# A change to a kernel

A Trainium2 kernel in Tile for eight cores. Each change is traced through the code before it is run; then its result is given, and at the end why.

## The inputs

From the reference program:

~~~python
D_MODEL = 1024
BATCH = 1
SEQ = 1024
DEPTH = 2
S5_WIDTH = D_MODEL // 2
S5_GROUP = 16
S5_GROUPS = S5_WIDTH // S5_GROUP
S5_STATE = 64
DT_MIN = 0.001
DT_MAX = 0.1
HEAD_DIM = 64
N_Q_HEADS = 8
N_KV_HEADS = 2
Q_PER_KV = N_Q_HEADS // N_KV_HEADS
ATT_WIDTH = N_Q_HEADS * HEAD_DIM
KV_WIDTH = N_KV_HEADS * HEAD_DIM
WINDOW = 128
BLOCK = 128
NUM_BUCKETS = 32
MAX_DISTANCE = 128
D_FF = ((8 * D_MODEL // 3 + 255) // 256) * 256
RMS_EPS = 1e-6
NEG_INF = -1e30
IN_WIDTH = S5_WIDTH + ATT_WIDTH + 2 * KV_WIDTH + 2 * D_MODEL
kernel_name = "hybrid_s5_swa_gated_encoder"
_drawn_inputs = setup_float32
def setup_float32(seed: int = 0) -> dict:
    key = jax.random.key(0)
    ks = jax.random.split(key, 24)
    f32 = jnp.float32
    nrm = lambda k, shape, s: jax.random.normal(k, shape, f32) * s
    G, P, H = S5_GROUPS, S5_STATE, S5_GROUP
    lam_im = jnp.broadcast_to(math.pi * jnp.arange(P, dtype=f32), (DEPTH, 2, G, P))
    return {
        "x": jax.random.normal(ks[0], (BATCH, SEQ, D_MODEL), f32),
        "norm1_g": 1.0 + nrm(ks[1], (DEPTH, D_MODEL), 0.02),
        "norm2_g": 1.0 + nrm(ks[2], (DEPTH, D_MODEL), 0.02),
        "final_g": 1.0 + nrm(ks[3], (D_MODEL,), 0.02),
        "w_in": nrm(ks[4], (DEPTH, D_MODEL, IN_WIDTH), D_MODEL ** -0.5),
        "s5_lambda_re": -0.5 + nrm(ks[5], (DEPTH, 2, G, P), 0.01),
        "s5_lambda_im": lam_im + nrm(ks[6], (DEPTH, 2, G, P), 0.01),
        "s5_log_dt": jax.random.uniform(ks[7], (DEPTH, 2, G), f32, math.log(DT_MIN), math.log(DT_MAX)),
        "s5_b_re": nrm(ks[8], (DEPTH, 2, G, P, H), (2 * H) ** -0.5),
        "s5_b_im": nrm(ks[9], (DEPTH, 2, G, P, H), (2 * H) ** -0.5),
        "s5_c_re": nrm(ks[10], (DEPTH, 2, G, H, P), P ** -0.5),
        "s5_c_im": nrm(ks[11], (DEPTH, 2, G, H, P), P ** -0.5),
        "s5_d": nrm(ks[12], (DEPTH, S5_WIDTH), 1.0),
        "s5_w_glu": nrm(ks[13], (DEPTH, S5_WIDTH, S5_WIDTH), S5_WIDTH ** -0.5),
        "attn_sink": nrm(ks[14], (DEPTH, N_Q_HEADS), 0.1),
        "rel_bias": nrm(ks[15], (NUM_BUCKETS, N_Q_HEADS), 0.1),
        "w_branch_a": nrm(ks[16], (DEPTH, S5_WIDTH, D_MODEL), S5_WIDTH ** -0.5),
        "w_branch_b": nrm(ks[17], (DEPTH, ATT_WIDTH, D_MODEL), ATT_WIDTH ** -0.5),
        "w_out": nrm(ks[18], (DEPTH, D_MODEL, D_MODEL), D_MODEL ** -0.5),
        "ffn_w_gate": nrm(ks[19], (DEPTH, D_MODEL, D_FF), D_MODEL ** -0.5),
        "ffn_w_up": nrm(ks[20], (DEPTH, D_MODEL, D_FF), D_MODEL ** -0.5),
        "ffn_w_down": nrm(ks[21], (DEPTH, D_FF, D_MODEL), D_FF ** -0.5),
    }
def setup_float32(seed=0):
    import zlib
    import numpy as np
    out = dict(_drawn_inputs(seed))
    spreads = {}
    factors = {'norm1_g': 7.339,
     'norm2_g': 2.683,
     'final_g': 3.003,
     's5_lambda_re': 8.0,
     'attn_sink': 8.0,
     'rel_bias': 7.718}
    for name, (base, spread) in spreads.items():
        noise = np.random.default_rng([zlib.crc32(name.encode()), seed]).standard_normal(out[name].shape)
        drawn = base * np.exp(spread * noise) if base else spread * noise
        out[name] = __import__('jax').numpy.asarray(drawn.astype(out[name].dtype))
    for name, factor in factors.items():
        out[name] = (out[name] * factor).astype(out[name].dtype)
    return out
def setup_inputs():
    return {k: jnp.asarray(v).astype(jnp.bfloat16) for k, v in setup_float32(0).items()}
~~~

## The kernel

This version passes the check below. Parts that the changes do not touch are left out, as marked.

~~~python
import math
import ml_dtypes
import numpy as np
import concourse.bass as bass
import concourse.tile as tile
from concourse import mybir
from concourse.masks import make_identity
ALL = ("core_a", "core_b", "hbm")
G8 = [list(range(8))]
BF = mybir.dt.bfloat16
FP = mybir.dt.float16
F32 = mybir.dt.float32
ALU = mybir.AluOpType
AF = mybir.ActivationFunctionType
AX = mybir.AxisListType
MAGIC = 12582912.0
TWO_PI = 6.2831850
FFW = [128, 128, 96]
FFC = [8, 8, 6]
PIECES = ((0, 1), (1, 1), (2, 2), (4, 2), (6, 2))
def input_shard_spec():
    return {
        "x": (None, ALL, None),
        "s5_lambda_re": (None, None, ALL, None),
        "s5_lambda_im": (None, None, ALL, None),
        "s5_log_dt": (None, None, ALL),
        "s5_b_re": (None, None, ALL, None, None),
        "s5_b_im": (None, None, ALL, None, None),
        "s5_c_re": (None, None, ALL, None, None),
        "s5_c_im": (None, None, ALL, None, None),
        "s5_d": (None, ALL),
        "attn_sink": (None, ALL),
        "rel_bias": (None, ALL),
        "ffn_w_gate": (None, None, ALL),
        "ffn_w_up": (None, None, ALL),
    }
def t5_bucket_np(rel):
    half = 16
    max_exact = 8
    ret = np.where(rel > 0, half, 0)
    n = np.abs(rel)
    nf = np.maximum(n, 1).astype(np.float32)
    large = max_exact + (
        np.log(nf / np.float32(max_exact)).astype(np.float32)
        / np.float32(math.log(128 / max_exact))
        * np.float32(half - max_exact)
    ).astype(np.int32)
    large = np.minimum(large, half - 1)
    return ret + np.where(n < max_exact, n, large)
def const_tables():
    rel = np.arange(512) - 255
    bucket = t5_bucket_np(rel)
    oh = np.zeros((33, 512), np.float32)
    for i, r in enumerate(rel):
        if abs(r) <= 128:
            oh[bucket[i], i] = 1.0
        else:
            oh[32, i] = -1e30
    perm = np.zeros((128, 128), np.float32)
    for p in range(128):
        perm[127 - p, p] = 1.0
    kk = np.zeros((128, 2, 40), np.float32)
    kk[:, 0, :8] = np.arange(7, -1, -1)
    kk[:, 1, :8] = np.arange(8)
    kk[:, 0, 8:16] = np.arange(1, 9)
    kk[:, 1, 8:16] = np.arange(8, 0, -1)
    kk[:, :, 16:32] = 8 * np.arange(16)
    kk[:, :, 32:] = 128 * np.arange(8)
    kj = kk.reshape(128, 80)
    rep = np.tile(np.eye(16, dtype=np.float32), (1, 8))
    return oh.astype(ml_dtypes.bfloat16), rep.astype(ml_dtypes.bfloat16), perm.astype(ml_dtypes.bfloat16), np.ascontiguousarray(kj)
def kernel(tc, ins, outs):
    nc = tc.nc
    out = outs[0]
    if len(out.shape) == 3:
        out = out[0]
    V, S, PE, GP, SY = nc.vector, nc.scalar, nc.tensor, nc.gpsimd, nc.sync
    oh_d, rep_d, perm_d, kj_d = [nc.inline_tensor(a, name=f"c_{i}") for i, a in enumerate(const_tables())]
    fscr = nc.dram_tensor("fscr", [512], BF, kind="Internal")
    fl = "p a b -> p (a b)"
    from contextlib import ExitStack
    with ExitStack() as es:
        es.enter_context(nc.allow_non_contiguous_dma(reason="small parameter loads"))
        es.enter_context(nc.allow_low_precision(reason="16-bit activations"))
        cst = es.enter_context(tc.sbuf_pool(name="cst", bufs=1))
        wp = es.enter_context(tc.sbuf_pool(name="wp", bufs=6))
        w2 = es.enter_context(tc.sbuf_pool(name="w2", bufs=1))
        act = es.enter_context(tc.sbuf_pool(name="act", bufs=1))
        tmp = es.enter_context(tc.sbuf_pool(name="tmp", bufs=1))
        pm = es.enter_context(tc.psum_pool(name="pm", bufs=4))
        pst = es.enter_context(tc.psum_pool(name="pst", bufs=3))
        ppo = es.enter_context(tc.psum_pool(name="ppo", bufs=1))
        def mm_t():
            return pm.tile([128, 512], F32, name="mm", tag="mm")
        def sm_t(dt=F32):
            return pst.tile([128, 512], dt, name="sm", tag="sm")
        def po_t(dt=F32):
            return ppo.tile([128, 512], dt, name="po", tag="po")
        chain = []
        depth = [4]
        DEP = mybir.DependencyInfo(mybir.DependencyClass.Sync, mybir.DependencyReason.DATA)
        def wload(out_ap, in_ap, gate=None):
            d = SY.dma_start(out=out_ap, in_=in_ap)
            if gate is not None:
                tc.add_manual_dep(d.ins, gate.ins.name, DEP, reason="weight stream window")
            if len(chain) >= depth[0]:
                tc.add_manual_dep(d.ins, chain[-depth[0]].ins.name,
                                  mybir.DependencyInfo(mybir.DependencyClass.Sync, mybir.DependencyReason.DATA),
                                  reason="weight stream depth")
            chain.append(d)
        def slot(shape):
            return wp.tile(shape, BF, name="wslot", tag="w")
        def load_w1(L):
            w = {}
            win = ins["w_in"][L].rearrange("(k p) n -> p k n", p=128)
            uvg = slot([128, 7168])
            uv = uvg[:, 0:5120].rearrange("p (k n) -> p k n", k=8)
            glr = uvg[:, 5120:7168].rearrange("p (c n) -> p c n", c=4)
            for kh in range(4):
                ks = slice(kh * 2, kh * 2 + 2)
                wload(uv[:, ks, 0:512], win[:, ks, 0:512])
            wload(uv[:, :, 512:640], win[:, :, 1152:1280])
            qk = slot([128, 8, 640])
            for kh in range(4):
                ks = slice(kh * 2, kh * 2 + 2)
                wload(qk[:, ks, :], win[:, ks, 512:1152])
            w["uv"], w["qk"], w["glr"] = uv, qk, glr
            return w
        def load_g(L, w, gate=None):
            win = ins["w_in"][L].rearrange("(k p) n -> p k n", p=128)
            for ab in range(2):
                g = slot([128, 8, 1024])
                for mh in range(2):
                    for kh in range(4):
                        ks = slice(kh * 2, kh * 2 + 2)
                        c0 = 1280 + ab * 1024 + mh * 512
                        wload(g[:, ks, mh * 512:mh * 512 + 512], win[:, ks, c0:c0 + 512], gate)
                        gate = None
                w["g%d" % ab] = g
            wload(w["glr"], ins["s5_w_glu"][L].rearrange("(p c) n -> p c n", c=4))
        def load_w2(L, w):
            ab_ = slot([128, 2, 4, 1024])
            for i, n in enumerate(("w_branch_a", "w_branch_b")):
                for hp in range(4):
                    ps_ = slice(hp * 32, hp * 32 + 32)
                    wload(ab_[ps_, i], ins[n][L].rearrange("(p c) n -> p c n", c=4)[ps_])
            w["ab"] = ab_
            w["out"] = slot([128, 8, 1024])
            for k in range(8):
                wload(w["out"][:, k], ins["w_out"][L].rearrange("(k p) n -> p k n", p=128)[:, k])
# ... lines 151 to 162 left out
        def prep_q(w, engs, i0=0):
            if i0 == 0:
                w["wq"] = act.tile([128, 8, 4, 2, 64], BF, name="wq", tag="hx1")
            wq = w["wq"]
            for i, e in enumerate(engs, i0):
                ks = slice(i * 4, i * 4 + 4)
                for hh in range(2):
                    e(wq[:, ks, :, hh, :], w["qk"][:, ks, hh * 256:hh * 256 + 256].rearrange("p k (t d) -> p k t d", t=4))
        qsrc = act.tile([128, 8, 2, 128], FP, name="qsrc")
        V.memset(qsrc[:], 0.0)
        ident = cst.tile([128, 128], BF, name="ident")
        make_identity(nc, ident[:])
        x_sb = act.tile([128, 1024], BF, name="x_sb", tag="fin")
        SY.dma_start(out=x_sb[:], in_=ins["x"][0])
        grow = cst.tile([40, 128], BF, name="grow")
        S.dma_start(out=grow[0:16, :], in_=ins["norm1_g"].rearrange("l (k p) -> (l k) p", p=128))
        prow = cst.tile([8, 3, 128], BF, name="prow")
        lrow = cst.tile([8, 2], BF, name="lrow")
        kj = cst.tile([128, 80], F32, name="kj")
        GP.dma_start(out=kj[:], in_=kj_d[:, :])
        GP.dma_start(out=grow[16:32, :], in_=ins["norm2_g"].rearrange("l (k p) -> (l k) p", p=128))
        GP.dma_start(out=grow[32:40, :], in_=ins["final_g"].rearrange("(k p) -> k p", p=128))
        W = load_w1(0)
        csb = cst.tile([128, 2, 2, 64], BF, name="csb")
        for i, n in enumerate(("s5_c_re", "s5_c_im")):
            GP.dma_start(out=csb[:, i], in_=ins[n].rearrange("l d g h p -> (d g h) l p"))
        oh = act.tile([33, 512], BF, name="oh", tag="th")
        GP.dma_start(out=oh[:], in_=oh_d[:, :])
        rb = cst.tile([33, 1], BF, name="rb")
        GP.dma_start(out=rb[0:32, :], in_=ins["rel_bias"][:, :])
        V.memset(rb[32:33, :], 1.0)
        drow = cst.tile([16, 8], BF, name="drow")
        GP.dma_start(out=drow[:], in_=ins["s5_d"].rearrange("l (g h) -> h (l g)", h=16))
        rep = cst.tile([16, 128], BF, name="rep")
        GP.dma_start(out=rep[:], in_=rep_d[:, :])
        perm = cst.tile([128, 128], BF, name="perm")
        GP.dma_start(out=perm[:], in_=perm_d[:, :])
        sink = cst.tile([128, 2], BF, name="sink")
        GP.dma_start(out=sink[:], in_=ins["attn_sink"].rearrange("l o -> o l").to_broadcast([128, 2]))
        bsb = cst.tile([128, 2, 8, 16], BF, name="bsb")
        for i, n in enumerate(("s5_b_re", "s5_b_im")):
            GP.dma_start(out=bsb[:, i], in_=ins[n].rearrange("l d (q s) p h -> (s p) (l d q) h", s=2))
        ones = cst.tile([128, 128], BF, name="ones")
        V.memset(ones[:], 1.0 / 1024)
        eps = cst.tile([128, 1], F32, name="eps")
        V.memset(eps[:], 1e-6)
        hpi = cst.tile([128, 1], F32, name="hpi")
        V.memset(hpi[:], math.pi / 2)
        spad = act.tile([128, 2, 4, 132], BF, name="spad")
        GP.memset(spad[:], 0.0)
        identh = cst.tile([128, 128], FP, name="identh")
        dmy = cst.tile([128, 4], F32, name="dmy")
        gains_f = cst.tile([128, 40], F32, name="gains_f")
        GOFF = (0, 16, 8, 24, 32)
        hT = act.tile([128, 8, 128], F32, name="hT")
        sm = cst.tile([128, 16, 8], F32, name="s5small")
        dt, lrdt, tn, den, t0, t1, cre, cim, m8 = [sm[:, i, :] for i in range(9)]
        a1r, a1i, nr = sm[:, 10, :], sm[:, 11, :], sm[:, 12, :]
        parf = cst.tile([128, 3, 8], F32, name="parf")
        lr, li = parf[:, 0, :], parf[:, 1, :]
        ex = cst.tile([128, 8, 16], F32, name="ex")
        pw = cst.tile([128, 4, 8, 40], F32, name="pw")
        ph, tt, cs_, sn_ = [pw[:, i] for i in range(4)]
        kkap = kj[:].rearrange("p (d k) -> p d k", d=2)
        cT = cst.tile([128, 2, 8, 16], BF, name="cT")
        cTn = cst.tile([128, 8, 16], BF, name="cTn")
        cz = cst.tile([128, 2, 8, 2, 16], BF, name="cz")
        GP.memset(cz[:], 0.0)
        dcolf = cst.tile([128, 2, 4], F32, name="dcolf")
        apr = cst.tile([128, 8, 16], F32, name="apr")
        api = cst.tile([128, 8, 16], F32, name="api")
        bb = cst.tile([128, 2, 8, 16], BF, name="bb")
        bt = cst.tile([128, 2, 8, 16], F32, name="bt")
        br = act.tile([128, 384], BF, name="br", tag="ya")
        bias_t = [cst.tile([128, 386], BF, name=f"bias{l_}") for l_ in range(2)]
        def warm(n, early=False):
            w_ = po_t()
            q_ = (qsrc if early else spad)[:].rearrange("p a b c -> p (a b c)")
            for _ in range(n):
                PE.matmul(w_[:], q_[:, 0:128], q_[:, 0:512], start=True, stop=True)
        def table(fn, ap):
            S.activation(dmy[:, 0:1], ap, fn, scale=0.0)
        def frac(dst, src, tmp_ap):
            V.tensor_scalar(tmp_ap, src, scalar1=MAGIC, scalar2=MAGIC, op0=ALU.add, op1=ALU.subtract)
            V.tensor_tensor(dst, src, tmp_ap, ALU.subtract)
        class Rms:
            def __init__(self, gi):
                self.gi = gi
                self.sq = act.tile([128, 8, 128], BF, name="sq", tag="t6")
                self.hg = act.tile([128, 8, 128], F32, name="hg")
                self.ps = sm_t()
            def ew(self, h_):
                ks = slice(h_ * 4, h_ * 4 + 4)
                S.activation(self.sq[:, ks].rearrange(fl), hT[:, ks].rearrange(fl), AF.Square)
            def gain(self, h_):
                ks = slice(h_ * 4, h_ * 4 + 4)
                g0 = GOFF[self.gi] + h_ * 4
                V.tensor_tensor(self.hg[:, ks], hT[:, ks], gains_f[:, g0:g0 + 4].unsqueeze(2).to_broadcast([128, 4, 128]), ALU.mult)
            def stat(self, h_):
                for k in range(h_ * 4, h_ * 4 + 4):
                    PE.matmul(self.ps[:, 0:128], ones[:], self.sq[:, k, :], start=(k == 0), stop=(k == 7))
            def root(self):
                rt = tmp.tile([128, 128], F32, name="rt")
                rs = tmp.tile([128, 128], F32, name="rs")
                S.activation(rt[:], self.ps[:, 0:128], AF.Sqrt, bias=eps[:])
                V.reciprocal(rs[:], rt[:])
                self.rt, self.rs = rt, rs
            def norm(self):
                hn = act.tile([128, 8, 128], FP, name="hn")
                for h_ in range(4):
                    ks = slice(h_ * 2, h_ * 2 + 2)
                    V.tensor_tensor(hn[:, ks], self.hg[:, ks], self.rs[:].unsqueeze(1).to_broadcast([128, 2, 128]), ALU.mult)
                self.hn = hn
                return hn
            def low(self):
                hlo = act.tile([128, 8, 128], FP, name="hlo")
                for h_ in range(2):
                    ks = slice(h_ * 4, h_ * 4 + 4)
                    V.tensor_tensor(self.hg[:, ks], self.hg[:, ks], self.rs[:].unsqueeze(1).to_broadcast([128, 4, 128]), ALU.mult)
                    V.tensor_tensor(hlo[:, ks], self.hg[:, ks], self.hn[:, ks], ALU.subtract)
                return hlo
        class Link:
            def __init__(self, bufs):
                self.cm = tc.collective(replica_groups=G8, shared_outs=bufs, sems=len(bufs))
                self.cc = self.cm.__enter__()
                self.free = list(self.cc.sems)
            def put(self, dst, src, **kw):
                sem = self.free.pop(0)
                self.cc.remote_dma_broadcast_einops(dst, src, remote_sem=sem, **kw)
                self.cc.wait_inc(sem, 16, acquire=[dst])
            def close(self):
                self.cm.__exit__(None, None, None)
        def link_a(P):
            qkr = act.tile([128, 2, 2048], FP, name="qkr", tag="hx0")
            P["qr"] = qkr[:, 0, :].rearrange("p (r i f) -> p r i f", r=8, i=2)
            P["kr"] = qkr[:, 1, :].rearrange("p (i r f) -> p i r f", r=8, i=2)
            P["v"] = act.tile([128, 8, 64], FP, name="v_sb")
            P["ur"] = act.tile([128, 8, 64], FP, name="ur")
            P["z"] = act.tile([128, 4, 128], FP, name="zall")
            P["y"] = act.tile([128, 4, 128], FP, name="yall")
            P["link"] = Link([P["ur"][:], P["kr"], P["v"][:], P["qr"], P["z"][:], P["y"][:]])
        def link_b():
            hx = [act.tile([128, 4, 8, 128], FP, name=f"hx{i}") for i in range(2)]
            ffr = [act.tile([128, FFC[j], 128], FP, name=f"ffr{j}", tag=("zy", "yo", "t4")[j]) for j in range(3)]
            hxo = [hx[a // 4][:, a % 4:a % 4 + n] for a, n in PIECES]
            return hx, hxo, ffr, Link(hxo + [f[:] for f in ffr])
        def proj_u(W, P):
            hn, uv = P["hn"], W["uv"]
            pu = mm_t()
            for k in range(8):
                PE.matmul(pu[:], hn[:, k, :], uv[:, k, 0:512], start=(k == 0), stop=(k == 7))
            us = act.tile([128, 8, 64], FP, name="us")
            P["us"] = S.copy(us[:].rearrange(fl), pu[:])
            P["link"].put(P["ur"][:], us[:], rearrange="R (c l) S f -> S (R c) l f", sizes={"l": 8})
        def proj_kqv(W, P, fills=()):
# ... lines 318 to 323 left out
            ks_ = act.tile([128, 2, 128], FP, name="ks_")
            vs = act.tile([128, 8, 64], FP, name="vs")
            for t in (4, 0, 1, 2, 3):
                dst = pq[:, t * 128:(t + 1) * 128] if t < 4 else pk_[:, 0:128]
                for k in range(8):
                    w_ = W["wq"][:, k, t].rearrange(fl) if t < 4 else W["qk"][:, k, 512:640]
                    for i, h_ in enumerate((hn, hlo)):
                        PE.matmul(dst, w_, h_[:, k, :], start=(k == 0 and i == 0), stop=(k == 7 and i == 1))
                if t == 4:
                    S.copy(ks_[:, 0, :], pk_[:, 0:128])
                    V.tensor_tensor(ks_[:, 1, :], pk_[:, 0:128], ks_[:, 0, :], ALU.subtract)
                    S.copy(vs[:].rearrange("p (a b) c -> p a b c", a=2),
                                  pv0[:, 0:128].rearrange("p (a c) -> p a c", a=2).unsqueeze(2).to_broadcast([128, 2, 4, 64]))
                    P["link"].put(P["kr"], ks_[:], repeat="R p i f -> S p i R f")
                    P["link"].put(P["v"][:], vs[:], rearrange="R p S f -> S p R f")
                    for f_ in fills:
# ... lines 340 to 350 left out
        class Gates:
            def __init__(self, W, hn):
                self.W, self.hn = W, hn
                self.gr = act.tile([128, 2, 8, 128], FP, name="gr", tag="hx1")
            def part(self, ab, mh):
                pg = mm_t()
                for mi in range(4):
                    m = mh * 4 + mi
                    for k in range(8):
                        PE.matmul(pg[:, mi * 128:(mi + 1) * 128], self.W["g%d" % ab][:, k, m * 128:(m + 1) * 128], self.hn[:, k, :],
                                  start=(k == 0), stop=(k == 7))
                S.activation(self.gr[:, ab, mh * 4:mh * 4 + 4, :].rearrange(fl), pg[:], AF.Tanh, scale=0.5)
        class S5:
            def __init__(self, Q, P):
                self.Q, self.P = Q, P
            def front(self, ur):
                ut = act.tile([128, 4, 8, 16], FP, name="ut")
                V.tensor_copy(ut[:].rearrange("p g l h -> p l g h"), ur[:].rearrange("p l (g h) -> p l g h", g=4))
                pt = sm_t(FP)
                for g in range(4):
                    PE.transpose(pt[:, g * 128:(g + 1) * 128], ut[:, g].rearrange("p l h -> p (l h)"), identh[:])
                U = act.tile([128, 4, 128], FP, name="U")
                S.copy(U[:].rearrange(fl), pt[:])
                self.U = U
            def drive(self):
                Q, U = self.Q, self.U
                self.vb = vb = act.tile([128, 2, 4, 128], BF, name="vb", tag="t3")
                for ri in range(2):
                    pv_ = sm_t()
                    for d_ in range(2):
                        for g in range(4):
# ... lines 382 to 384 left out
                            PE.matmul(pv_[s * 64:s * 64 + 64, dg * 128:(dg + 1) * 128],
                                      Q["wb"][:, ri, dg, s * 64:s * 64 + 64], r_, start=True, stop=True)
                    S.copy(vb[:, ri].rearrange(fl), pv_[:])
            def rotate(self, ri):
                vb, et = self.vb, self.Q["et"]
                if ri == 0:
                    self.T1 = act.tile([128, 2, 4, 128], BF, name="T1", tag="t0")
                    self.T2 = act.tile([128, 2, 4, 128], BF, name="T2", tag="t1")
                T1, T2 = self.T1, self.T2
                V.tensor_tensor(T1[:, ri].rearrange(fl), vb[:, ri].rearrange(fl), et[:, 0].rearrange(fl), ALU.mult)
                V.tensor_tensor(T2[:, ri].rearrange(fl), vb[:, ri].rearrange(fl), et[:, 1].rearrange(fl), ALU.mult)
                if ri == 1:
                    self.T3 = act.tile([128, 2, 4, 128], BF, name="T3", tag="t2")
                    self.wsc = act.tile([128, 2, 4, 128], BF, name="wsc", tag="t3")
            def scan(self, ri):
                T1, T2, T3 = self.T1, self.T2, self.T3
                V.tensor_tensor(T3[:, ri].rearrange(fl), T1[:, ri].rearrange(fl), T2[:, 1 - ri].rearrange(fl),
                                ALU.subtract if ri else ALU.add)
                V.tensor_tensor_scan(self.wsc[:, ri].rearrange(fl), self.Q["d0"][:].rearrange(fl), T3[:, ri].rearrange(fl), 0.0,
                                     ALU.mult, ALU.add)
            def unrot(self):
                T1, T2, wsc, et = self.T1, self.T2, self.wsc, self.Q["et"]
                for ri in range(2):
                    V.tensor_tensor(T1[:, ri].rearrange(fl), wsc[:, ri].rearrange(fl), et[:, 0].rearrange(fl), ALU.mult)
                    V.tensor_tensor(T2[:, ri].rearrange(fl), wsc[:, ri].rearrange(fl), et[:, 1].rearrange(fl), ALU.mult)
                for ri in range(2):
                    op = ALU.add if ri else ALU.subtract
                    V.tensor_tensor(spad[:, ri, 0:2, 2:130], T1[:, ri, 0:2], T2[:, 1 - ri, 0:2], op)
                    V.tensor_tensor(spad[:, ri, 2:4, 128:0:-1], T1[:, ri, 2:4], T2[:, 1 - ri, 2:4], op)
            def local(self):
                self.py = py = [sm_t(), sm_t()]
                for s in range(2):
                    for gq in range(2):
                        PE.matmul(py[s][:, gq * 128:(gq + 1) * 128], self.U[:, gq * 2 + s, :], self.Q["dm"][:, gq * 2 + s, :],
                                  start=(gq == 0), stop=False, skip_group_check=True)
            def carry(self):
                py = self.py
                for ri in range(2):
                    for gq in range(2):
                        for d_ in range(2):
                            dg = d_ * 2 + gq
                            o = 1 if d_ == 0 else 2
                            for s in range(2):
                                PE.matmul(py[s][:, gq * 128:(gq + 1) * 128], spad[s * 64:s * 64 + 64, ri, dg, o:o + 128],
                                          self.Q["ca"][s * 64:s * 64 + 64, ri, dg].rearrange(fl),
                                          start=False, stop=True, skip_group_check=True)
            def gelu1(self):
                self.ysq = ysq = act.tile([128, 2, 256], F32, name="ysq", tag="t6")
                for s in range(2):
                    S.activation(ysq[:, s, :], self.py[s][:, 0:256], AF.Square)
                for s in range(2):
                    V.scalar_tensor_tensor(ysq[:, s, :], ysq[:, s, :], 1.0 / 0.044715, self.py[s][:, 0:256], op0=ALU.add, op1=ALU.mult)
            def gelu3(self):
                S.activation(self.ysq[:].rearrange("p a b -> p (a b)"), self.ysq[:].rearrange("p a b -> p (a b)"), AF.Tanh,
                             scale=0.7978845608028654 * 0.044715)
            def gelu2(self):
                self.zt = zt = act.tile([128, 8, 4, 16], FP, name="zt")
                for s in range(2):
                    for gq in range(2):
                        V.scalar_tensor_tensor(zt[:, :, gq * 2 + s, :],
                                               self.ysq[:, s, gq * 128:(gq + 1) * 128].rearrange("p (l h) -> p l h", l=8), 1.0,
                                               self.py[s][:, gq * 128:(gq + 1) * 128].rearrange("p (l h) -> p l h", l=8),
                                               op0=ALU.add, op1=ALU.mult)
            def send(self):
                zy = act.tile([64, 8, 128], FP, name="zy")
                for hf in range(2):
                    pz = sm_t(FP)
                    for i in range(4):
                        l_ = hf * 4 + i
                        PE.transpose(pz[0:64, i * 128:(i + 1) * 128], self.zt[:, l_].rearrange("p g h -> p (g h)"), identh[:])
                    src = pz[0:64, :].rearrange("p (l c) -> p l c", l=4)
                    dst = zy[:].rearrange("p r f -> p (r f)").rearrange("p (c l) -> p l c", l=8)[:, hf * 4:hf * 4 + 4, :]
                    (V.tensor_copy if hf else S.copy)(dst, src)
                self.P["link"].put(self.P["z"][:], zy[:], rearrange="R (i o) S f -> S (R i) o f", sizes={"i": 16})
        class Attn:
            def __init__(self, P, bias_l):
                self.P, self.bias = P, bias_l
                self.yo = act.tile([64, 8, 128], FP, name="yo")
                self.negm = act.tile([128, 8], F32, name="negm")
                self.rsum = act.tile([128, 8], F32, name="rsum")
                self.st = {}
            def geo(self, b):
                lo, hi = max(b - 1, 0), min(b + 1, 7)
                return lo, hi, (hi - lo + 1) * 128, 1 if b == 7 else 0
            def score(self, b):
                lo, hi, nk, off = self.geo(b)
                c0 = 0 if b == 7 else 1 + (lo - (b - 1)) * 128
                psc = mm_t()
                PE.matmul(psc[:, 0:nk + 1], ident[:], self.bias[:, c0:c0 + nk + 1], start=True, stop=False, skip_group_check=True)
                for n_, (qi, ki) in enumerate(((0, 0), (1, 0), (0, 1))):
                    PE.matmul(psc[:, off:off + nk], self.P["qr"][:, b, qi, :], self.P["kr"][:, ki, lo:hi + 1, :], start=False,
                              stop=(n_ == 2), skip_group_check=True)
                V.tensor_reduce(self.negm[:, b:b + 1], psc[:, 0:nk + 1], AX.X, ALU.max, negate=True)
                pr = tmp.tile([128, 386], FP, name="pr", tag="pr", bufs=3)
                S.activation(pr[:, 0:nk + 1], psc[:, 0:nk + 1], AF.Exp, bias=self.negm[:, b:b + 1], accum_out=self.rsum[:, b:b + 1])
                self.st[b] = pr
            def prob(self, b):
                lo, hi, nk, off = self.geo(b)
                pr = self.st[b]
                V.reciprocal(self.rsum[:, b:b + 1], self.rsum[:, b:b + 1])
                dg = tmp.tile([128, 128], FP, name="dg", tag="dg", bufs=2)
                V.tensor_scalar(dg[:], identh[:], scalar1=self.rsum[:, b:b + 1], scalar2=4.0, op0=ALU.mult, op1=ALU.mult)
                self.st[b] = (pr, dg)
            def flip(self, b):
                lo, hi, nk, off = self.geo(b)
                pr, dg = self.st[b]
                ptp = sm_t()
                for j in range(nk // 128):
                    PE.matmul(ptp[:, j * 128:(j + 1) * 128], pr[:, off + j * 128:off + (j + 1) * 128], dg[:], start=True, stop=True)
                pT = tmp.tile([128, 384], FP, name="pT", tag="pT", bufs=2)
                S.copy(pT[:, 0:nk], ptp[:, 0:nk])
                self.st[b] = pT
            def value(self, b):
                lo, hi, nk, off = self.geo(b)
                pT = self.st[b]
                i = b % 4
                if i == 0:
                    self.po = po_t()
                for j in range(nk // 128):
                    PE.matmul(self.po[0:64, i * 128:(i + 1) * 128], self.P["v"][:, lo + j, :], pT[:, j * 128:(j + 1) * 128],
                              start=(j == 0), stop=(j == nk // 128 - 1))
                if i == 3:
                    (V.tensor_copy if b == 7 else S.copy)(self.yo[:, b - 3:b + 1, :].rearrange(fl), self.po[0:64, :])
            def send(self):
                self.P["link"].put(self.P["y"][:], self.yo[:], rearrange="R (i o) S f -> S (R i) o f", sizes={"i": 16})
                self.P["link"].close()
        class Mix:
            def __init__(self, W, gr, zall, yall):
                self.W, self.gr, self.z, self.y = W, gr, zall, yall
                self.mgb = act.tile([128, 8, 128], FP, name="mgb", tag="t4")
                self.mga = act.tile([128, 8, 128], FP, name="mga", tag="t5")
            def glu(self):
                th = act.tile([128, 4, 128], FP, name="th")
                ya = act.tile([128, 4, 128], FP, name="ya")
                pgl = mm_t()
                for m in range(4):
                    for co in range(4):
                        PE.matmul(pgl[:, m * 128:(m + 1) * 128], self.W["glr"][:, co, m::4], self.z[:, co, :], start=(co == 0), stop=(co == 3))
                S.activation(th[:].rearrange(fl), pgl[:], AF.Tanh, scale=0.25)
                V.scalar_tensor_tensor(ya[:].rearrange(fl), th[:].rearrange(fl), 1.0, self.z[:].rearrange(fl), op0=ALU.add, op1=ALU.mult)
                self.ya = ya
            def branch(self, i, mh, first):
# ... lines 527 to 534 left out
                                  src[:, co, :], start=(co == 0), stop=(co == 3))
                V.scalar_tensor_tensor(dst[:, ms, :], self.gr[:, i, ms, :], 1.0, pb_[:].rearrange("p (a b) -> p a b", a=4),
                                       op0=ALU.add, op1=ALU.mult)
                if not first:
                    V.tensor_tensor(self.mga[:, ms, :], self.mga[:, ms, :], self.mgb[:, ms, :], ALU.add)
            def out(self, r):
                po_ = [mm_t(), mm_t()]
                for kh in range(2):
                    for mh in range(2):
                        for mi in range(4):
                            m = mh * 4 + mi
                            for k in range(kh * 4, kh * 4 + 4):
                                PE.matmul(po_[mh][:, mi * 128:(mi + 1) * 128], self.W["out"][:, k, m * 128:(m + 1) * 128],
                                          self.mga[:, k, :], start=(k == 0 and mi == 0), stop=(k == 7), skip_group_check=True)
                        if kh == 1:
                            ms = slice(mh * 4, mh * 4 + 4)
                            V.scalar_tensor_tensor(hT[:, ms, :], po_[mh][:].rearrange("p (a b) -> p a b", a=4), 0.125, hT[:, ms, :],
                                                   op0=ALU.mult, op1=ALU.add)
                            r.ew(mh)
                r.gain(0)
                r.gain(1)
                r.stat(0)
                r.stat(1)
        def ffn(L, W, r, lb, fill, mid, nxt):
            r.root()
            table(AF.Silu, r.rt[:, 0:1])
            hn2 = r.norm()
            hx, hxo, ffr, link = lb
            for o, (a, n) in zip(hxo, PIECES):
                link.put(o, hn2[:, a:a + n, :], repeat="R p k f -> S p k R f")
            fill()
            for j in range(3):
                w_ = FFW[j]
                fs_ = act.tile([w_, 8, 128], FP, name=f"ffs{j}", tag=f"t{j}")
                al = (sm_t, sm_t, sm_t, po_t) if j == 1 else (mm_t,) * 4
                pgu = [[al[0](), al[1]()], [al[2](), al[3]()]]
                for k in range(8):
                    for i in range(2):
                        for half in range(2):
                            PE.matmul(pgu[half][i][0:w_, :], W["gu"][:, k, i, j * 128:j * 128 + w_],
                                      hx[k // 4][:, k % 4, half * 4:half * 4 + 4, :], start=(k == 0), stop=(k == 7))
                for half in range(2):
                    sg = tmp.tile([128, 512], FP, name="sg", tag="pr", bufs=3)
                    S.activation(sg[0:w_, :], pgu[half][0][0:w_, :], AF.Silu)
                    V.tensor_tensor(fs_[:, half * 4:half * 4 + 4, :].rearrange(fl), pgu[half][1][0:w_, :], sg[0:w_, :], ALU.mult)
                link.put(ffr[j][:], fs_[:], rearrange="R (o i) S f -> S (R i) o f", sizes={"i": 16})
                if j == 2:
                    link.close()
                mid(j)
            table(AF.Sqrt, ffr[0][:, 0, 0:1])
            pdn = [mm_t(), mm_t()]
            for j in range(3):
                for mh in range(2):
                    for mi in range(4):
                        m = mh * 4 + mi
                        for co in range(FFC[j]):
                            PE.matmul(pdn[mh][:, mi * 128:(mi + 1) * 128], W["dn%d" % j][:, co, m * 128:(m + 1) * 128],
                                      ffr[j][:, co, :], start=(j == 0 and mi == 0 and co == 0),
                                      stop=(j == 2 and co == FFC[j] - 1), skip_group_check=True)
                    if j == 2:
                        ms = slice(mh * 4, mh * 4 + 4)
                        V.tensor_tensor(hT[:, ms, :], pdn[mh][:].rearrange("p (a b) -> p a b", a=4), hT[:, ms, :], ALU.add)
                        nxt.ew(mh)
                        nxt.gain(mh)
            nxt.stat(0)
            nxt.stat(1)
        def setup_a():
            V.tensor_copy(prow[:, 2, :].rearrange("a (s p) -> a s p", s=2), lrow[:].unsqueeze(2).to_broadcast([8, 2, 64]))
            V.tensor_copy(identh[:], ident[:])
            ptp_ = po_t(BF)
            for i in range(3):
                PE.transpose(ptp_[:, i * 8:i * 8 + 8], prow[:, i, :], ident[0:8, 0:8])
            V.tensor_copy(parf[:].rearrange(fl), ptp_[:, 0:24])
        def setup_a1():
            S.activation(dt, parf[:, 2, :], AF.Exp)
        def setup_a2():
            V.tensor_tensor(lrdt, lr, dt, ALU.mult)
            V.tensor_tensor(tn, li, dt, ALU.mult)
            V.tensor_scalar(tn, tn, scalar1=1.0 / (2 * math.pi), scalar2=None, op0=ALU.mult)
            frac(tn, tn, t0)
        def setup_b():
            for l_ in range(2):
                rr = slice(l_ * 4, l_ * 4 + 4)
                V.tensor_tensor(ex[:, rr].rearrange("p (d q) k -> p d q k", d=2),
                                lrdt[:, rr].rearrange("p (d q) -> p d q", d=2).unsqueeze(3).to_broadcast([128, 2, 2, 16]),
                                kkap[:, :, 0:16].unsqueeze(2).to_broadcast([128, 2, 2, 16]), ALU.mult)
            S.activation(m8, lrdt, AF.Exp, scale=8.0)
            S.activation(ex[:], ex[:], AF.Exp)
            for l_ in range(2):
                rr = slice(l_ * 4, l_ * 4 + 4)
                V.tensor_tensor(ph[:, rr].rearrange("p (d q) k -> p d q k", d=2),
                                tn[:, rr].rearrange("p (d q) -> p d q", d=2).unsqueeze(3).to_broadcast([128, 2, 2, 40]),
                                kkap.unsqueeze(2).to_broadcast([128, 2, 2, 40]), ALU.mult)
            frac(ph, ph, tt)
            V.scalar_tensor_tensor(tt, ph, -1.0, ph, op0=ALU.mult, op1=ALU.max)
        def setup_c():
            S.activation(sn_, ph, AF.Sin, scale=TWO_PI)
            S.activation(cs_, tt, AF.Sin, scale=-TWO_PI, bias=hpi[:])
        def setup_d():
            V.tensor_tensor(apr[:], ex[:], cs_[:, :, 0:16], ALU.mult)
            V.tensor_tensor(api[:], ex[:], sn_[:, :, 0:16], ALU.mult)
        def setup_g():
            pdc = po_t()
            PE.matmul(pdc[:, 0:8], rep[:], drow[:], start=True, stop=True)
            S.copy(dcolf[:].rearrange(fl), pdc[:, 0:8])
            ptg = sm_t(BF)
            PE.transpose(ptg[:, 0:40], grow[:], ident[0:40, 0:40])
            S.copy(gains_f[:, 16:40], ptg[:, 16:40])
# ... lines 643 to 656 left out
        def setup_e1(e=V):
            for d_, col in ((0, 8), (1, 15)):
                for src, dst in ((apr, a1r), (api, a1i)):
                    e.tensor_copy(dst.rearrange("p (l d q) -> p l d q", l=2, d=2)[:, :, d_, :],
                                  src[:].rearrange("p (l d q) k -> p l d q k", l=2, d=2)[:, :, d_, :, col])
            e.tensor_tensor(t0, lr, lr, ALU.mult)
            e.tensor_tensor(t1, li, li, ALU.mult)
            e.tensor_tensor(den, t0, t1, ALU.add)
            V.reciprocal(den, den)
            setup_n(e)
        def setup_n(e):
            e.tensor_scalar(nr, a1r, scalar1=-1.0, scalar2=None, op0=ALU.add)
        def setup_e2(e=V):
            e.tensor_tensor(t0, nr, lr, ALU.mult)
            e.tensor_tensor(t1, a1i, li, ALU.mult)
            e.tensor_tensor(t0, t0, t1, ALU.add)
            e.tensor_tensor(cre, t0, den, ALU.mult)
            e.tensor_tensor(t0, a1i, lr, ALU.mult)
            e.tensor_tensor(t1, nr, li, ALU.mult)
            e.tensor_tensor(t0, t0, t1, ALU.subtract)
            e.tensor_tensor(cim, t0, den, ALU.mult)
        def setup_f(e):
            creb = cre.unsqueeze(2).to_broadcast([128, 8, 16])
            cimb = cim.unsqueeze(2).to_broadcast([128, 8, 16])
            e.tensor_tensor(bt[:, 0], bsb[:, 0], creb, ALU.mult)
            e.tensor_tensor(bt[:, 1], bsb[:, 1], cimb, ALU.mult)
            e.tensor_tensor(bb[:, 0], bt[:, 0], bt[:, 1], ALU.subtract)
            e.tensor_tensor(bt[:, 0], bsb[:, 1], creb, ALU.mult)
            e.tensor_tensor(bt[:, 1], bsb[:, 0], cimb, ALU.mult)
            e.tensor_tensor(bb[:, 1], bt[:, 0], bt[:, 1], ALU.add)
        shp = [128, 4, 8, 16]
        class Tab:
            def __init__(self, L):
                self.L = L
                self.rr = slice(L * 4, L * 4 + 4)
                self.wx = w2.tile([128, 2, 4, 15, 16], BF, name="wx")
                GP.memset(self.wx[:, :, 0:2, 8:15, :], 0.0)
                GP.memset(self.wx[:, :, 2:4, 0:7, :], 0.0)
                self.ca = w2.tile([128, 2, 4, 8, 16], BF, name="ca")
                self.q = {"ca": self.ca}
            def pk(self, t, lo):
                return t[:, self.rr, lo:lo + 8].unsqueeze(3).to_broadcast(shp)
            def hb(self, t):
                return t[:, self.rr, :].unsqueeze(2).to_broadcast(shp)
            def cmul(self, e, sfx, dsts, ar, ai, br_, bi, op):
                ta = cst.tile(shp, BF, name="sta" + sfx)
                tb = cst.tile(shp, BF, name="stb" + sfx)
                e.tensor_tensor(ta[:], ar, br_, ALU.mult)
                e.tensor_tensor(tb[:], ai, bi, ALU.mult)
                for dst, sl in dsts:
                    e.tensor_tensor(dst, ta[:, sl], tb[:, sl], op)
            def expand_w(self):
                self.xw = xw = act.tile([128, 2, 4, 8, 16], BF, name="xw", tag="t0")
                for i, t in enumerate((apr, api)):
                    S.copy(xw[:, i], self.pk(t, 0))
            def expand(self):
                self.xe = xe = act.tile([128, 2, 4, 8, 16], BF, name="xe", tag="t1")
                for i, t in enumerate((cs_, sn_)):
                    S.copy(xe[:, i], t[:, self.rr, 32:40].unsqueeze(3).to_broadcast(shp))
                self.xf = xf = cst.tile([128, 2, 4, 16], BF, name="xf")
                for i, t in enumerate((cs_, sn_)):
                    S.copy(xf[:, i], t[:, self.rr, 16:32])
            def drive(self, ris=(0, 1)):
                wx, xw = self.wx, self.xw
                for ri in ris:
                    b0, b1, op = ((bb[:, 0], bb[:, 1], ALU.subtract), (bb[:, 1], bb[:, 0], ALU.add))[ri]
                    self.cmul(V, "v", [(wx[:, ri, 0:2, 0:8, :], slice(0, 2)), (wx[:, ri, 2:4, 7:15, :], slice(2, 4))],
                              xw[:, 0], xw[:, 1], self.hb(b0), self.hb(b1), op)
            def carry(self, ri):
                b0, b1 = ((cT[:, 0], cT[:, 1]), (cTn, cT[:, 0]))[ri]
                self.cmul(GP, "g", [(self.ca[:, ri], slice(0, 4))], self.pk(apr, 8), self.pk(api, 8), self.hb(b0), self.hb(b1),
                          ALU.subtract)
            def rot(self, e=V):
                et = w2.tile([128, 2, 4, 128], BF, name="et")
                pa = act.tile([128, 4, 128], BF, name="etp", tag="t3")
                pb = act.tile([128, 4, 128], BF, name="etq", tag="t5")
                v = "p r (a b) -> p r a b"
                xe, xf = self.xe, self.xf
                def fine(i):
                    return xf[:, i].unsqueeze(2).to_broadcast(shp)
                for i, op in enumerate((ALU.subtract, ALU.add)):
                    e.tensor_tensor(pa[:].rearrange(v, b=16), xe[:, i], fine(0), ALU.mult)
                    e.tensor_tensor(pb[:].rearrange(v, b=16), xe[:, 1 - i], fine(1), ALU.mult)
                    e.tensor_tensor(et[:, i], pa[:], pb[:], op)
                self.q["et"] = et
                d0 = w2.tile([128, 4, 128], F32, name="d0")
# ... lines 743 to 745 left out
            def flip(self, al):
                wb = w2.tile([128, 2, 4, 128], BF, name="wb")
                for ri in range(2):
                    pt = al[ri](BF)
                    for dg in range(4):
                        j0 = 0 if dg < 2 else 7
                        PE.transpose(pt[:, dg * 128:(dg + 1) * 128], self.wx[:, ri, dg, j0:j0 + 8, :].rearrange(fl), ident[:])
                    S.copy(wb[:, ri].rearrange(fl), pt[:])
                self.q["wb"] = wb
            def near(self, al):
                wx, L = self.wx, self.L
                dm = w2.tile([128, 4, 128], FP, name="dm")
                pd = al()
                pv = pd[:].rearrange("p (q l s h) -> p q s l h", q=2, l=8, s=2)
                for gq in range(2):
                    for lp in range(8):
                        n = 0
                        for d_ in range(2):
                            dg = d_ * 2 + gq
                            for ri in range(2):
                                PE.matmul(pd[:, gq * 256 + lp * 32:gq * 256 + lp * 32 + 32], wx[:, ri, dg, 7 - lp:15 - lp, :].rearrange(fl),
                                          cz[:, ri, L * 4 + dg].rearrange(fl), start=(n == 0), stop=(n == 3))
                                n += 1
                for gq in range(2):
# ... lines 770 to 775 left out
        def bias_start():
            pf = po_t()
            PE.matmul(pf[0:1, :], rb[:], oh[:], start=True, stop=True)
            fs = cst.tile([1, 512], BF, name="fs")
            S.copy(fs[:], pf[0:1, :])
            GP.dma_start(out=fscr[:].unsqueeze(0), in_=fs[:])
        def bias_mid():
            GP.dma_start(out=br[:], in_=bass.AP(fscr, 0, [[1, 128], [1, 384]]))
        def bias_end():
            pbm = po_t()
            PE.matmul(pbm[:, 0:384], perm[:], br[:], start=True, stop=True)
            for l_ in range(2):
                S.copy(bias_t[l_][:, 1:385], pbm[:, 0:384])
                for c_ in (0, 385):
                    V.tensor_copy(bias_t[l_][:, c_:c_ + 1], sink[:, l_:l_ + 1])
        def attend(A, plan):
            for it in range(11):
                if it < 8:
                    A.score(it)
                if 0 <= it - 2 < 8:
                    A.flip(it - 2)
                if 0 <= it - 3 < 8:
                    A.value(it - 3)
                if 0 <= it - 1 < 8:
                    A.prob(it - 1)
                for f in plan.get(it, ()):
                    f()
        ET = mybir.EngineType
        with tc.manual_schedule(engines={ET.PE, ET.Activation, ET.DVE, ET.Pool}):
# ... lines 805 to 811 left out
            for half in range(2):
                pt = sm_t(BF)
                for k in range(4):
                    kk_ = half * 4 + k
                    PE.transpose(pt[:, k * 128:(k + 1) * 128], x_sb[:, kk_ * 128:(kk_ + 1) * 128], ident[:])
                (S.copy if half else V.tensor_copy)(hT[:, half * 4:half * 4 + 4, :].rearrange(fl), pt[:])
            ptg = po_t(BF)
            PE.transpose(ptg[:, 0:16], grow[0:16, :], ident[0:16, 0:16])
# ... lines 820 to 825 left out
            for L in range(2):
                P = {}
                link_a(P)
                r.root()
                if L == 0:
                    setup_p()
# ... lines 832 to 848 left out
                G = Gates(W, P["hn"])
                A = Attn(P, bias_t[L])
                if L == 0:
# ... lines 852 to 856 left out
                    G.part(0, 0)
                    tab.rot(GP)
                    s5.front(P["ur"])
                    setup_f(V)
# ... lines 861 to 888 left out
                        3: (s5.gelu3,),
                        4: (s5.gelu2,),
                        5: (s5.send,),
                    }
                attend(A, plan)
                A.send()
                M = Mix(W, G.gr, P["z"], P["y"])
                if L == 0:
                    G.part(1, 0)
                    tab1 = Tab(1)
                M.glu()
                G.part(1, 1)
                M.branch(0, 0, True)
                M.branch(0, 1, True)
                table(AF.Sqrt, M.mga[:, 0, 0:1])
                if L == 0:
                    tab1.expand_w()
                    tab1.expand()
                M.branch(1, 0, False)
                M.branch(1, 1, False)
                if L == 0:
                    tab1.drive()
                r = Rms(2 * L + 1)
                lb = link_b()
                M.out(r)
                if L == 0:
                    Wn = load_w1(1)
                    load_g(1, Wn)
                    load_w2(1, Wn)
                r2 = r
                r = Rms(2 * L + 2) if L == 0 else Rms(4)
                def fill():
                    if L == 0:
                        tab1.near(po_t)
                        tab1.flip((sm_t, sm_t))
                        tab1.rot()
                        tab1.carry(0)
                        tab1.carry(1)
                    else:
                        warm(14)
                def mid(j):
                    if L == 0 and j == 2:
                        prep_q(Wn, (V.tensor_copy, V.tensor_copy))
                ffn(L, W, r2, lb, fill, mid, r)
                if L == 0:
                    tab = tab1
                    W = Wn
            r.root()
            hf = r.norm()
            fin = act.tile([128, 8, 128], BF, name="fin")
            fall = [act.tile([128, 8, 512], BF, name=f"fall{i}", tag=f"hx{i}") for i in range(2)]
            with tc.collective(replica_groups=G8, shared_outs=[fall[0][:], fall[1][:]], sems=4) as cc:
                for i in range(4):
                    pt = sm_t(FP)
                    for k in range(2):
                        PE.transpose(pt[:, k * 128:(k + 1) * 128], hf[:, i * 2 + k, :], identh[:])
                    (V.tensor_copy if i % 2 else S.copy)(fin[:, i * 2:i * 2 + 2, :].rearrange(fl), pt[:, 0:256])
                    cc.remote_dma_broadcast_einops(fall[i // 2][:, :, (i % 2) * 256:(i % 2) * 256 + 256],
                                                   fin[:, 2 * i:2 * i + 2, :].rearrange(fl), remote_sem=cc.sems[i],
                                                   repeat="R p f -> S p R f")
                for i in range(4):
                    cc.wait_inc(cc.sems[i], 16, acquire=[fall[i // 2][:, :, (i % 2) * 256:(i % 2) * 256 + 256]])
            for i in range(4):
                (SY if i % 2 else S).dma_start(
                    out=out[:, 256 * i:256 * i + 256].rearrange("(r p) d -> p r d", p=128),
                    in_=fall[i // 2][:, :, (i % 2) * 256:(i % 2) * 256 + 256])
~~~

## The check

Each version is built for the chip and then run in the instruction-level simulator with its race detector on. The run must end, and the outputs must be finite and agree with the reference within bounds. A version can fail by a data race, a semaphore race, a deadlock, NaN or inf, wrong values, a read of memory that it has not written, or a refusal by the build. The simulator fills memory that was never written with NaN and refuses most reads of bytes that still belong to an earlier tile. Tile gives a tile its slot at its first write; tiles of one tag take their slots in the order in which the code first writes them, while other ready work may be reordered; a deadlock over slots is found when the kernel is built.

## Change 1, to the kernel above

~~~diff
--- before.py
+++ after.py
@@ -4,6 +4,8 @@
 import concourse.bass as bass
 import concourse.tile as tile
 from concourse import mybir
+from concourse.kernels.custom_comms.operand import get_peer_info
+from concourse.libnrt import ArmIdentity
 from concourse.masks import make_identity
 ALL = ("core_a", "core_b", "hbm")
 G8 = [list(range(8))]
@@ -34,6 +36,12 @@
         "ffn_w_gate": (None, None, ALL),
         "ffn_w_up": (None, None, ALL),
     }
+def routes(arm):
+    base = arm.logical - arm.logical % 8
+    mates = [ArmIdentity(arm.node_id_4 * 128 + k, n=512) for k in range(128)]
+    mates = {a.logical - base: a.pa for a in mates if a.logical // 8 == base // 8}
+    total = sum(bin(get_peer_info(mates[j], mates[0]).peer_dma_mask).count("1") for j in range(8))
+    return get_peer_info(arm.pa, mates[0]), total
 def t5_bucket_np(rel):
     half = 16
     max_exact = 8
@@ -97,6 +105,7 @@
         def po_t(dt=F32):
             return ppo.tile([128, 512], dt, name="po", tag="po")
         chain = []
+        fall = []
         depth = [4]
         DEP = mybir.DependencyInfo(mybir.DependencyClass.Sync, mybir.DependencyReason.DATA)
         def wload(out_ap, in_ap, gate=None):
@@ -582,6 +591,10 @@
                     link.close()
                 mid(j)
             table(AF.Sqrt, ffr[0][:, 0, 0:1])
+            if L == 1:
+                fall.extend(act.tile([128, 8, 512], BF, name=f"fall{i}", tag=f"hx{i}") for i in range(2))
+                V.memset(fall[0][:], 0.0)
+                GP.memset(fall[1][:], 0.0)
             pdn = [mm_t(), mm_t()]
             for j in range(3):
                 for mh in range(2):
@@ -936,18 +949,22 @@
             r.root()
             hf = r.norm()
             fin = act.tile([128, 8, 128], BF, name="fin")
-            fall = [act.tile([128, 8, 512], BF, name=f"fall{i}", tag=f"hx{i}") for i in range(2)]
             with tc.collective(replica_groups=G8, shared_outs=[fall[0][:], fall[1][:]], sems=4) as cc:
                 for i in range(4):
                     pt = sm_t(FP)
                     for k in range(2):
                         PE.transpose(pt[:, k * 128:(k + 1) * 128], hf[:, i * 2 + k, :], identh[:])
                     (V.tensor_copy if i % 2 else S.copy)(fin[:, i * 2:i * 2 + 2, :].rearrange(fl), pt[:, 0:256])
-                    cc.remote_dma_broadcast_einops(fall[i // 2][:, :, (i % 2) * 256:(i % 2) * 256 + 256],
-                                                   fin[:, 2 * i:2 * i + 2, :].rearrange(fl), remote_sem=cc.sems[i],
-                                                   repeat="R p f -> S p R f")
-                for i in range(4):
-                    cc.wait_inc(cc.sems[i], 16, acquire=[fall[i // 2][:, :, (i % 2) * 256:(i % 2) * 256 + 256]])
+                for arm in tc.SwitchCoreId([mybir.EngineType.Pool]):
+                    me = arm.logical % 8
+                    root, total = routes(arm)
+                    for i in range(4):
+                        piece = fall[i // 2][:, me, (i % 2) * 256:(i % 2) * 256 + 256]
+                        cc.remote_dma(piece, fin[:, 2 * i:2 * i + 2, :].rearrange(fl), remote_sem=cc.sems[i], pid=root.peer_pid,
+                                      routing_id=root.peer_routing_id, dma_engine_mask=root.peer_dma_mask)
+                    if me == 0:
+                        for i in range(4):
+                            cc.wait_inc(cc.sems[i], total, acquire=[fall[i // 2][:, :, (i % 2) * 256:(i % 2) * 256 + 256]])
             for i in range(4):
                 (SY if i % 2 else S).dma_start(
                     out=out[:, 256 * i:256 * i + 256].rearrange("(r p) d -> p r d", p=128),
~~~

### Trace

1. The hunks in order.
- Imports: `get_peer_info` and `ArmIdentity` are added.
- New function `routes(arm)`: builds the eight mates of a core's group and returns the peer info from this core to mate 0, plus `total`, a popcount sum over eight senders.
- `fall = []` at kernel scope.
- In `ffn`, for `L == 1`: two tiles `fall0`, `fall1` ([128, 8, 512] BF, tags `hx0`, `hx1`, pool `act`), one memset on Vector and one on Pool.
- Tail: the old `fall` list, four broadcasts and four `wait_inc(…, 16)` go. A Pool switch over core ids replaces them: four `remote_dma` per core to the root, and four waits with `total` on the core with `me == 0`. The output DMAs are unchanged.

2. Names. `fall = []` is a local of `kernel`. `ffn` only calls `fall.extend`, so the name resolves by closure. The generator makes two tiles with explicit names and tags. The tail reads `fall[0]` and `fall[1]` after `ffn(1, …)` has run, so the list holds two entries. `root` in the tail is a new local; `r.root()` is an attribute and is not shadowed. This closes.

3. Slots. Is there a cycle over `hx0`/`hx1`, where `act` has `bufs=1`?
- In layer 1 the writers of tag `hx0` are `qkr`, then `hx[0]`, then `fall[0]`. For `hx1` they are the layer's earlier tiles (`gr` among them), then `hx[1]`, then `fall[1]`.
- The last readers of `hx` are the gate/up matmuls `hx[k // 4][:, k % 4, half * 4:half * 4 + 4, :]`, trips j = 0, 1, 2.
- The memsets stand after that loop. On Vector the memset follows the j = 2 product with `sg`, which itself needs those matmuls. `link.close()` was issued at j == 2.
- The down matmuls read `ffr` and `dn`, not `hx`. Nothing ahead of the memset waits on anything behind it, so there is no cycle.

4. Sizes and operands. One `fall` tile is 8 × 512 × 2 = 8192 bytes per partition. `hx` is 4 × 8 × 128 × 2 = 8192 bytes. The tag does not grow. Both memsets write SBUF, which Vector and Pool may write. The operand rules are met.

5. Can a memset on the root overwrite a piece that a fast peer has already delivered? The memsets are local writes to tiles that are later named in `shared_outs=[fall[0][:], fall[1][:]]`. The collective opens after them in the code, and Tile's collectives have ready signals that peers wait for. Those signals follow earlier accesses of the shared outputs. The previous version needed the same guard against late readers of `hx`. The order holds provided `remote_dma` honours the signal as the broadcast did; the printed lines do not show otherwise.

6. Shapes and indices of the pieces.
- i = 0: `fall[0][:, me, 0:256]`, [128, 256]; source `fin[:, 0:2, :]` flattened to [128, 256].
- i = 1: `fall[0][:, me, 256:512]` from `fin[:, 2:4, :]`.
- i = 3: `fall[1][:, me, 256:512]` from `fin[:, 6:8, :]`.
- Eight values of `me` fill indices 0 to 7 of the root's tile. The store reads `(r p) d -> p r d`, so index r must be the sender. The old form `R p f -> S p R f` put sender R there too. The layout on the root is right.

7. Semaphore counts. The old wait was 16 per semaphore. The new wait is `total`, the sum over j of set bits in sender j's mask toward mate 0. Sender j passes `dma_engine_mask=root.peer_dma_mask` from the same function with itself as first argument. If each engine in the mask adds one, the sum over j = 0..7 equals `total`, self-send included. The Trainium skill's page on DMA says each participating engine posts a strongly ordered +1 after its data, which agrees with counting engines, although that page speaks of local DMAs. The constant 16 belonged to the broadcast and need not match. Each `cc.sems[i]` serves one piece index, so no increment from another i can meet the wait. On cores 1 to 7 no increment arrives and none is awaited. No hang follows from the printed lines.

8. Removed waits. The four `wait_inc(…, 16, acquire=…)` guarded the stores on every core. On the root their replacements cover the same four regions. On cores 1 to 7 the stores depend only on the memsets, and Tile tracks that local write-then-read. No peer writes those cores' `fall`, since every `pid` is the root's. So there is neither an unordered access nor a read of unwritten bytes there.

9. What do cores 1 to 7 then store? Tracing core 3:
- `V.memset(fall[0][:], 0.0)` and `GP.memset(fall[1][:], 0.0)` fill 2 × 4096 zeros per partition.
- In the arm, `me = 3` and the destination is `fall[i // 2][:, 3, …]` at the root's `pid`. That names an address on core 0, not on core 3.
- `if me == 0` is false.
- The store loop lies outside the switch: `out[:, 256 * i:256 * i + 256]` receives `fall[i // 2]`, all eight r. Core 3 writes 1024 × 1024 zeros.

Its own rows 384 to 511 are zero too, because its own piece went only to the root.

10. Does any line close that? `input_shard_spec` lists inputs only, and nothing printed gives the output to core 0 alone. Before the change every core held and stored the whole result. If all copies are compared, seven of eight are zeros, finite and far outside bounds, since the final gains are about 3. If only the root's copy is compared, the zeros are harmless. The printed text says that the outputs must agree with the reference and names no core.

11. Remaining places. `fin` is written by Scalar and Vector copies before each `remote_dma` reads it, and those are tracked dependencies. The added Vector memset sits ahead of the hT addition on the same queue and only delays it. The bodies of proj_kqv, branch, drive, load_w2, near, rot and setup_p are partly left out, and none bears on the tail.

12. Weighing. Slots, layout, operand legality and counts on the root close, with `remote_dma`'s handshake and increment rule as the smaller unknowns. The finding that stands is step 9, certain on every schedule: seven cores store zeros. Finite but wrong values are forecast, with a sizeable chance of a pass if only core 0's copy is read.

Verdict before the run: it gives wrong values (chance of passing: 42 in 100).

### Result

The version passed the check.

## Why change 1 passed

A near version read memory that it had not written, or went out of bounds:

~~~text
concourse.bass_interp.WorkerFailure: Worker process crashed during simulation: 2 (exit code 1), 3 (exit code 1), 4 (exit code 1)
Worker 2 raised RuntimeError: Attempt to read data for sbuf tensor fall0_2948 (id: 261) accessed memory that's potentially conflicting with
- hx0_2485 (line 313, id: 238)
(The other workers' errors are in this exception's `raised`, and on stderr.)
~~~

From that version to this one:

~~~diff
--- before.py
+++ after.py
@@ -106,4 +106,5 @@
             return ppo.tile([128, 512], dt, name="po", tag="po")
         chain = []
+        fall = []
         depth = [4]
         DEP = mybir.DependencyInfo(mybir.DependencyClass.Sync, mybir.DependencyReason.DATA)
@@ -591,4 +592,8 @@
                 mid(j)
             table(AF.Sqrt, ffr[0][:, 0, 0:1])
+            if L == 1:
+                fall.extend(act.tile([128, 8, 512], BF, name=f"fall{i}", tag=f"hx{i}") for i in range(2))
+                V.memset(fall[0][:], 0.0)
+                GP.memset(fall[1][:], 0.0)
             pdn = [mm_t(), mm_t()]
             for j in range(3):
@@ -945,5 +950,4 @@
             hf = r.norm()
             fin = act.tile([128, 8, 128], BF, name="fin")
-            fall = [act.tile([128, 8, 512], BF, name=f"fall{i}", tag=f"hx{i}") for i in range(2)]
             with tc.collective(replica_groups=G8, shared_outs=[fall[0][:], fall[1][:]], sems=4) as cc:
                 for i in range(4):
~~~

The place most likely to break was the store on the seven cores that receive nothing. The stores run on every core and read all of `fall[0]` and `fall[1]`, while every `remote_dma` goes to the root. On those cores only `V.memset(fall[0][:], 0.0)` and `GP.memset(fall[1][:], 0.0)` write the tiles.

In the near version `fall` was made after `r.norm()` and never written locally. On worker 2 a read of `fall0` met bytes that still belonged to `hx0`, and the message names that pair; by the code, only the stores read `fall0`. Workers 3 and 4 failed too, but their errors are not printed. The rule comes from that message and the check's text: a tile owns its slot from its first write, and most reads of bytes that still belong to an earlier tile are refused, the stores' here among them. The memsets are that first write, placed after the gate/up matmuls, the last readers of `hx`.

On the root, the waits gate the stores: `wait_inc` executes nothing itself, but later accesses of the `acquire` regions wait, and after the join for the largest total over the arms.

Seven cores therefore store zeros, and the run passed. Likely only the root's output counts; the message does not say. The chip is not run.

The trace in hindsight. Steps 10 and 12 went wrong, at the verdict. The mechanism of step 9 is right: "Core 3 writes 1024 × 1024 zeros." Step 10 then took "names no core" as ground for a fault in all copies, without a line that compares them. The diff pointed the other way: pieces sent only to the root, waits under `if me == 0`, and zeros written deliberately on all cores fit an output read from one core. The printed code did not settle this, so the forecast of wrong values deserved less weight.

Step 7 says that on cores 1 to 7 "none is awaited"; the others are padded up to the largest total, and after the join their stores wait for it, so the statement is wrong as it stands, though it led to no fault. Step 8 gave the saving fact, that the stores depend on the memsets, in one clause, without noting that tag `hx0` would otherwise still hold `hx0`'s bytes. Its "depend only on the memsets" is too strong for the same reason as step 7: after the join, those stores also wait for the padded count. Step 5 left the remote signal open; the race detector reported nothing.

To carry over. When an all-core broadcast becomes a send to one root, check that each other core still writes every tile its unchanged stores read, after the slot's earlier tile is finished with. Do not forecast wrong values from the other cores' outputs unless something printed shows they are compared.
